# A change to a kernel

A Trainium2 kernel in Tile. Each change is traced through the code before it is run; then its result is given, and at the end why.

## The inputs

From the reference program:

~~~python
D_MODEL = 1024
BATCH = 1
SEQ = 512
DEPTH = 1
HEAD_DIM = 64
DIFF_HEADS = 8
DIFF_VDIM = 2 * HEAD_DIM
NSA_HEADS = 16
NSA_GROUPS = 4
NSA_HPG = NSA_HEADS // NSA_GROUPS
CMP_BLOCK = 32
CMP_STRIDE = 16
CMP_HIDDEN = 256
SEL_BLOCK = 64
SEL_TOP = 16
WINDOW = 512
FORCED_SCORE = 1e4
D_FF = 4 * D_MODEL
ROPE_THETA = 10000.0
EPS = 1e-6
Q_BLOCK = 128
DIFF_QK = DIFF_HEADS * 2 * HEAD_DIM
DIFF_V = DIFF_HEADS * DIFF_VDIM
NSA_Q = NSA_HEADS * HEAD_DIM
NSA_KV = NSA_GROUPS * HEAD_DIM
NSA_GATE = NSA_HEADS * 3
MERGE_GATE = 2 * D_MODEL
COLUMN_SPLITS = (DIFF_QK, DIFF_QK, DIFF_V, NSA_Q, NSA_KV, NSA_KV, NSA_KV, NSA_KV, NSA_KV, NSA_KV, NSA_GATE, MERGE_GATE)
D_IN = DIFF_QK * 2 + DIFF_V + NSA_Q + 6 * NSA_KV + NSA_GATE + MERGE_GATE
DEPTH_2 = 2
N_HEADS_A = D_MODEL // HEAD_DIM
WIDTH_A = N_HEADS_A * HEAD_DIM
N_Q_HEADS_B = D_MODEL // HEAD_DIM
N_KV_HEADS_B = 4
GROUP_B = N_Q_HEADS_B // N_KV_HEADS_B
WIDTH_B = N_Q_HEADS_B * HEAD_DIM
WINDOW_2 = 128
def setup_inputs(seed=0):
    out = dict(first_inputs(seed))
    for name, value in second_inputs(seed + 1).items():
        if name != "x":
            out[name + "_2"] = value
    return out
def setup_inputs(seed=0):
    import zlib
    import numpy as np
    out = dict(_drawn_inputs(seed))
    spreads = {}
    factors = {'ln_mix_g': 3.172,
     'diff_q_norm_g': 5.131,
     'diff_k_norm_g': 6.444,
     'diff_lambda_q1': 8.0,
     'diff_lambda_k2': 3.293,
     'diff_subln_g': 5.649,
     'nsa_q_norm_g': 8.0,
     'nsa_k_norm_g': 8.0,
     'cmp_pos_k': 8.0,
     'cmp_pos_v': 3.539,
     'ln_mlp_g': 3.121,
     'norm_a_g_2': 8.0,
     'b_forget_2': 8.0,
     'qnorm_a_g_2': 8.0,
     'knorm_a_g_2': 8.0,
     'kv_norm_g_2': 8.0,
     'knorm_b_g_2': 8.0,
     'norm_b_g_2': 8.0,
     'qnorm_b_g_2': 8.0,
     'sinks_2': 55.136}
    for name, (base, spread) in spreads.items():
        noise = np.random.default_rng([zlib.crc32(name.encode()), seed]).standard_normal(out[name].shape)
        drawn = base * np.exp(spread * noise) if base else spread * noise
        out[name] = __import__('jax').numpy.asarray(drawn.astype(out[name].dtype))
    for name, factor in factors.items():
        out[name] = (out[name] * factor).astype(out[name].dtype)
    return out
~~~

## The kernel

This version passes the check below. Parts that the changes do not touch are left out, as marked.

~~~python
import math
from contextlib import ExitStack
import numpy as np
import concourse.bass as bass
import concourse.tile as tile
from concourse import mybir
from concourse._compat import with_exitstack
F32 = mybir.dt.float32
F32R = mybir.dt.float32r
I32 = mybir.dt.int32
AF = mybir.ActivationFunctionType
ALU = mybir.AluOpType
AX = mybir.AxisListType
P = 128
S = 512
D = 1024
NT = 4
EPS = 1e-6
BIG = 1e30
def _const_layout():
    off, cur = {}, 0
    for name, n in (("ident", 128), ("mc", 512), ("mcmp", 128), ("cos", 128), ("sin", 128),
                    ("cosc", 32), ("sinc", 32), ("ms", 256), ("invf", 8), ("u", 512)):
        off[name] = (cur, n)
        cur += n
    return off, cur
# ... lines 27 to 29 left out
    def put(name, a):
        o, w = off[name]
        c[:, o:o + w] = np.asarray(a, np.float32).reshape(P, w)
# ... lines 33 to 54 left out
    return c
def two_pi_parts(n=7, bits=8):
    from fractions import Fraction
    pi = Fraction(314159265358979323846264338327950288419716939937510582097494, 10 ** 59)
    rest, out = 2 * pi, []
    for _ in range(n):
        e = math.floor(math.log2(float(rest)))
        q = Fraction(2) ** (e - bits + 1)
        v = (rest // q) * q
        out.append(float(v))
        rest -= v
    return out
class Net:
    def __init__(self, ctx, tc, a, cst, out):
        self.tc, self.nc, self.a, self.out = tc, tc.nc, a, out
        nc = self.nc
        psum = bass.MemoryType.PSUM
        self.cp = ctx.enter_context(tc.tile_pool(name="cp", bufs=1))
        self.sp = ctx.enter_context(tc.tile_pool(name="sp", bufs=1))
        self.pp = ctx.enter_context(tc.tile_pool(name="pp", bufs=1, space=psum))
        self.dp = ctx.enter_context(tc.tile_pool(name="dp", bufs=1, space=bass.MemoryType.DRAM))
        self.n = 0
        self.cst_dram = cst
        self.c_off, _ = _const_layout()
        w = self.c_off["cos"][0]
        ct = self.cp.tile([P, w], F32, name="consts")
        nc.scalar.dma_start(ct, cst[:, :w])
        self.c = {k: ct[:, o:o + n] for k, (o, n) in self.c_off.items() if o < w}
        self.ident = self.c["ident"]
        self.mhalf = self.cp.tile([P, 16], F32, name="mhalf")
        nc.gpsimd.memset(self.mhalf, -0.5)
    BUFS = dict(b8=10, q4=4, wh=3, wr=2, xk=3, T3=3, T2=3, T01=3, p0=1, p1=3, st=5, nw=5, tab=3, sm=10, s16=30)
    PBUFS = dict(dn=3, s=2, tp=2, pv=1)
    def t(self, tag, shape, dt=F32):
        self.n += 1
        return self.sp.tile(shape, dt, tag=tag, name=f"{tag}_{self.n}", bufs=self.BUFS[tag])
    def ps(self, tag, shape):
        self.n += 1
        return self.pp.tile(shape, F32, tag=tag, name=f"ps{tag}_{self.n}", bufs=self.PBUFS[tag])
    def const(self, tag, first, last):
        o, (p, n) = self.c_off[first][0], self.c_off[last]
        v = self.t(tag, [P, p + n - o])
        self.nc.scalar.dma_start(v, self.cst_dram[:, o:p + n])
        return {k: v[:, a - o:a - o + m] for k, (a, m) in self.c_off.items() if o <= a <= p}
    def dram(self, name, shape):
        return self.dp.tile(shape, F32, name=name)
    def sm(self, n, dt=F32):
        return self.t("sm" if n > 16 else "s16", [P, n], dt)
    def vec(self, name, ap):
        n = ap.shape[-1]
        v = self.sm(n)
        self.nc.sync.dma_start(v, ap.partition_broadcast(P))
        return v
    def split(self, hi, lo, x):
        self.nc.scalar.copy(hi, x)
        self.nc.vector.tensor_sub(lo, x, hi.bitcast(F32))
    def split_scaled(self, hi, lo, x, s):
        self.nc.scalar.mul(hi, x, s)
        self.nc.vector.scalar_tensor_tensor(lo, x, s, hi.bitcast(F32), op0=ALU.mult, op1=ALU.subtract)
    def weights(self, w, nk, cols, gain=None, k0=0):
        nc = self.nc
        n = sum(c[1] for c in cols)
        per = 4 if n <= 256 else 3
        res = []
        k = 0
        while k < nk:
            m = min(per, nk - k)
            u = self.t("wh", [P, 2, m, n], F32R)
            hi, lo = u[:, 0], u[:, 1]
            raw = self.t("wr", [P, m, n])
            o = 0
            for c0, cn in cols:
                nc.sync.dma_start(
                    raw[:, :, o:o + cn],
                    w[(k0 + k) * P:(k0 + k + m) * P, c0:c0 + cn].rearrange("(c p) n -> p c n", p=P))
                o += cn
            if gain is None:
                nc.scalar.copy(hi, raw)
                nc.vector.tensor_sub(lo, raw, hi.bitcast(F32))
            else:
                for i in range(m):
                    g = gain[:, k0 + k + i:k0 + k + i + 1]
                    nc.scalar.mul(hi[:, i], raw[:, i], g)
                    nc.vector.scalar_tensor_tensor(lo[:, i], raw[:, i], g, hi[:, i].bitcast(F32),
                                                   op0=ALU.mult, op1=ALU.subtract)
            res.append([(hi[:, i], lo[:, i]) for i in range(m)])
            k += m
        return res
    def mm3(self, ps, left, right, start, stop):
        nc = self.nc
        (lh, ll), (rh, rl) = left, right
        nc.tensor.matmul(ps, lh, rh, start=start, stop=False)
        nc.tensor.matmul(ps, lh, rl, start=False, stop=False)
        nc.tensor.matmul(ps, ll, rh, start=False, stop=stop)
    def dense_tok(self, x, w, n, evac, single=False):
        nk = sum(len(u) for u in w)
        cut = lambda v, t: tuple(a[:, t * P:(t + 1) * P] for a in v)
        if single or n > 256:
            for t in range(NT):
                ps = self.ps("dn", [P, 1, n])
                k = 0
                for u in w:
                    for wk in u:
                        self.mm3(ps[:, 0], cut(x[k], t), wk, k == 0, k == nk - 1)
                        k += 1
                evac(ps, t, 1)
            return
        pss = [self.ps("dn", [P, 2, n]) for _ in range(2)]
        k0 = 0
        for u in w:
            last = k0 + len(u) == nk
            for t in range(NT):
                for i, wk in enumerate(u):
                    self.mm3(pss[t // 2][:, t % 2], cut(x[k0 + i], t), wk, k0 + i == 0 and t % 2 == 0,
                             last and i == len(u) - 1 and t % 2 == 1)
                if last and t % 2 == 1:
                    evac(pss[t // 2], t - 1, 2)
            k0 += len(u)
    def dense_feat(self, x, w, m, evac, halves=False):
        nk = sum(len(u) for u in w)
        cut = lambda v, j: tuple(a[:, j * P:(j + 1) * P] for a in v)
        pss = [self.ps("dn", [P, S]) for _ in range(m)]
        if halves:
            for h in range(2):
                for j in range(m):
                    k = 0
                    for u in w:
                        for wk in u:
                            self.mm3(pss[j][:, h * 256:(h + 1) * 256], cut(wk, j),
                                     tuple(v[:, h * 256:(h + 1) * 256] for v in x[k]), k == 0, k == nk - 1)
                            k += 1
                    if h == 1:
                        evac(j, pss[j])
            return
        k0 = 0
        for u in w:
            last = k0 + len(u) == nk
            for j in range(m):
                for i, wk in enumerate(u):
                    self.mm3(pss[j], cut(wk, j), x[k0 + i], k0 + i == 0, last and i == len(u) - 1)
                if last:
                    evac(j, pss[j])
            k0 += len(u)
    def rstd(self, ss, n, w, eps=None):
        nc = self.nc
        v = self.sm(w)
        if eps is None:
            nc.gpsimd.tensor_scalar(v, ss, 1.0 / n, EPS, op0=ALU.mult, op1=ALU.add)
        else:
            nc.vector.scalar_tensor_tensor(v, ss, 1.0 / n, eps, op0=ALU.mult, op1=ALU.add)
        r = self.sm(w)
        nc.gpsimd.tensor_tensor(r, v, self.mhalf[:, :w], op=ALU.pow)
        return r
    def feat_tiles(self):
        tl = [[self.t("b8", [P, 4, S], F32R) for _ in range(2)] for _ in range(2)]
        return tl, [(tl[0][k // 4][:, k % 4, :], tl[1][k // 4][:, k % 4, :]) for k in range(8)]
    def sumsq(self, x, acc):
        j = self.t("nw", [P, 512])
        n = x.shape[-1]
        self.nc.scalar.activation(j[:, :n], x, AF.Square, accum_out=acc)
# ... lines 215 to 228 left out
    def gain_row(self, ap):
        g = self.t("p0", [P, D])
        self.nc.sync.dma_start(g, ap.partition_broadcast(P))
        return g
    def rope_tab(self, gvec, scale, cos, sin, nt):
        nc = self.nc
        tab = self.t("tab", [P, 2, nt, 64]) if nt > 1 else self.cp.tile([P, 2, nt, 64], F32, name="tabc")
# ... lines 236 to 247 left out
    def head_norm(self, ps, nh):
        nc = self.nc
        v = ps.rearrange("p (h d) -> p h d", d=64)
        sq = self.t("nw", [P, nh, 64])
        nc.scalar.activation(sq.rearrange("p h d -> p (h d)"), ps, AF.Square)
        ss = self.sm(nh)
        nc.vector.tensor_reduce(ss, sq, axis=AX.X, op=ALU.add)
        return v, self.rstd(ss, 64, nh)
    def qk_rope(self, ps, tab, t0, nt, dst):
        nc = self.nc
        v, r = self.head_norm(ps.rearrange("p t n -> p (t n)"), nt * 4)
# ... lines 259 to 271 left out
        nc.vector.tensor_tensor(dst.rearrange("p t (h d) -> p t h d", d=64), y, u, op=ALU.add)
    def q_stacks(self, src, gain=None):
        nc = self.nc
        ps = self.ps("tp", [P, S])
        for t in range(NT):
            nc.tensor.transpose(ps[:, t * P:(t + 1) * P], src(t), self.ident)
        out = []
        for h in range(2):
            st = self.t("st", [P, S], F32R)
            a, b = slice(64 * h, 64 * h + 64), slice(64 - 64 * h, 128 - 64 * h)
            if gain is None:
                nc.scalar.copy(st[a], ps[a])
                nc.vector.tensor_sub(st[b], ps[a], st[a].bitcast(F32))
            else:
                nc.scalar.mul(st[a], ps[a], gain[a])
                nc.vector.scalar_tensor_tensor(st[b], ps[a], gain[a], st[a].bitcast(F32),
                                               op0=ALU.mult, op1=ALU.subtract)
            out.append(st)
        return out
    def k_stacks(self, src):
        nc = self.nc
        ps = self.ps("tp", [P, S])
        for t in range(NT):
            nc.tensor.transpose(ps[:, t * P:(t + 1) * P], src(t), self.ident)
        out = []
        for h in range(2):
            xk = self.t("xk", [P, 2, S], F32R)
            a, b = slice(64 * h, 64 * h + 64), slice(64 - 64 * h, 128 - 64 * h)
            self.split(xk[a, 0], xk[a, 1], ps[a])
            nc.sync.dma_start(xk[b].bitcast(F32), xk[a].bitcast(F32))
            out.append((xk[:, 0], xk[:, 1]))
        return out
    def etiles(self):
        e01 = self.t("T01", [P, 384])
        e2 = self.t("T2", [P, 384])
        e3 = self.t("T3", [P, 512])
        return [e01[:, 0:128], e01[:, 128:384], e2, e3]
    def scores(self, q, k, e, st, extra=None):
        nc = self.nc
        kh, kl = k
        for t in range(NT - 1, -1, -1):
# ... lines 313 to 316 left out
            nc.tensor.matmul(ps[:, :n], qt, kl[:, :n], start=False, stop=(extra is None))
            if extra is not None:
                fq, fk = extra
                nc.tensor.matmul(ps[:, :n], fq[:, t * P:(t + 1) * P], fk[:, :n], start=False, stop=True)
            nc.vector.tensor_tensor_reduce(e[t], ps[:, :n], self.c["mc"][:, S - n:], 1.0, 3e38,
                                           ALU.add, ALU.min, st[:, t:t + 1])
            nc.scalar.activation(e[t], e[t], AF.Exp, bias=st[:, t:t + 1], scale=-1.0,
                                 accum_out=st[:, 4 + t:5 + t])
    def scale_rows(self, e, r):
        for t in range(NT):
            self.nc.gpsimd.tensor_scalar(e[t], e[t], r[:, t:t + 1], 1.0, op0=ALU.mult, op1=ALU.mult)
    def p_transposed(self, e):
        nc = self.nc
        res = []
        for js in ((0,), (1,), (2, 3)):
            n = sum(4 - j for j in js) * P
            ps = self.ps("tp", [P, S])
            o = 0
            at = []
            for j in js:
                at.append((o, (4 - j) * P))
                for t in range(j, NT):
                    nc.tensor.transpose(ps[:, o:o + P], e[t][:, j * P:(j + 1) * P], self.ident)
                    o += P
            pt = self.t("p0" if js == (0,) else "p1", [P, 2, n], F32R)
            self.split(pt[:, 0], pt[:, 1], ps[:, :n])
            res += [(pt[:, 0, a:a + w], pt[:, 1, a:a + w]) for a, w in at]
        return res
    def pv(self, ov, pt, vs, start, stop):
        nc = self.nc
        for j in range(NT):
            for i in range(2):
                nc.tensor.matmul(ov[:, j * P:], vs(j), pt[j][i], start=(start and j == 0 and i == 0),
                                 stop=(stop and j == NT - 1 and i == 1))
    def o_merge(self, y, ov, h):
        nc = self.nc
        a, b = slice(64 * h, 64 * h + 64), slice(64 - 64 * h, 128 - 64 * h)
        tmp = self.t("nw", [P, S])
        nc.scalar.copy(tmp[a], ov[b])
        nc.vector.tensor_add(y[a], ov[a], tmp[a])
    def recip_rows(self, st, gate=None, extra=None):
        nc = self.nc
        r = self.sm(4)
        nc.vector.reciprocal(r, st[:, 4:8])
        if gate is not None:
            nc.vector.tensor_tensor(r, r, gate, op=ALU.mult)
        return r
    def load_x(self):
        x = self.a["x"]
        xs = []
        for i in range(2):
            xt = self.t("b8", [P, 2, D])
            for j in range(2):
                self.nc.sync.dma_start(xt[:, j], x[0, (2 * i + j) * P:(2 * i + j + 1) * P, :])
                xs.append(xt[:, j])
        return xs
    def norm_all(self, xs, g):
        tl, x = self.feat_tiles()
        for t in range(NT):
            ss = self.sm(2)
            for h in range(2):
                self.sumsq(xs[t][:, h * 512:(h + 1) * 512], ss[:, h:h + 1])
            s1 = self.sm(1)
            self.nc.vector.tensor_tensor(s1, ss[:, 0:1], ss[:, 1:2], op=ALU.add)
            self.norm_tile(tl, t, xs[t], s1, g)
        return x
    def sigm2(self, ps):
        th = self.t("nw", [P, S])
        self.nc.scalar.activation(th, ps, AF.Tanh, scale=0.5)
        return th
    def diff_setup(self):
# ... lines 388 to 399 left out
        nl = self.cp.tile([P, 1], F32, name="neglam")
# ... lines 401 to 403 left out
        sg = self.cp.tile([P, 1], F32, name="subln")
# ... lines 405 to 407 left out
    def diff_inproj(self, p):
        a = self.a
        w = a["w_in"][0]
        qk = [self.t("q4", [P, NT, 256]) for _ in range(2)]
        for i, c0 in ((1, 1024), (0, 0)):
            wt = self.weights(w, 8, [(c0 + 256 * p, 256)])
            self.dense_tok(self.h, wt, 256, lambda ps, t0, nt: self.qk_rope(
                ps, self.dtab[i], t0, nt, qk[i][:, t0:t0 + nt]))
        vs = self.t("b8", [P, NT, 2, 2, 128], F32R)
        wt = self.weights(w, 8, [(2048 + 256 * p, 256)])
        self.dense_tok(self.h, wt, 256, lambda ps, t0, nt: self.split(
            vs[:, t0:t0 + nt, :, 0, :], vs[:, t0:t0 + nt, :, 1, :],
            ps.rearrange("p t (h e) -> p t h e", e=128)))
        return qk, vs
    def diff_head(self, qk, vs, hh, dst):
# ... lines 423 to 426 left out
        for c in range(2):
            e, st = self.etiles(), self.sm(8)
            self.scores(q[c], ks[c], e, st)
            es.append(e)
            sts.append(st)
        r = self.recip_rows(sts[1])
        cf = self.sm(4)
        nc.vector.scalar_tensor_tensor(cf, sts[0][:, 4:8], self.neglam, r, op0=ALU.mult, op1=ALU.mult)
        for t in range(NT):
            nc.vector.scalar_tensor_tensor(es[0][t], es[1][t], cf[:, t:t + 1], es[0][t],
                                           op0=ALU.mult, op1=ALU.add)
        pt = self.p_transposed(es[0])
        o = self.t("nw", [P, NT, 128])
        for tp in range(2):
            po = self.ps("pv", [P, 2, 2, 128])
            for i in range(2):
                t = tp * 2 + i
                dst_ps = po[:, i].rearrange("p c e -> p (c e)")
                for j in range(t + 1):
                    rhs = vs[:, j, hh].rearrange("p c e -> p (c e)")
                    for part in range(2):
                        nc.tensor.matmul(dst_ps, pt[j][part][:, (t - j) * P:(t - j + 1) * P], rhs,
                                         start=(j == 0 and part == 0), stop=(j == t and part == 1))
            osl = o[:, tp * 2:tp * 2 + 2]
            nc.scalar.copy(osl, po[:, :, 0])
            nc.vector.tensor_add(osl, osl, po[:, :, 1])
        sq = self.t("nw", [P, NT, 128])
        nc.scalar.activation(sq, o, AF.Square)
        ss = self.sm(4)
        nc.vector.tensor_reduce(ss, sq, axis=AX.X, op=ALU.add)
        le = self.sm(4)
        nc.vector.scalar_tensor_tensor(le, sts[0][:, 4:8], EPS, sts[0][:, 4:8], op0=ALU.mult, op1=ALU.mult)
        r = self.rstd(ss, 128, 4, eps=le)
        nc.vector.tensor_tensor(o, o, r.unsqueeze(2).to_broadcast([P, NT, 128]), op=ALU.mult)
        ps = self.ps("tp", [P, S])
        for t in range(NT):
            nc.tensor.transpose(ps[:, t * P:(t + 1) * P], o[:, t], self.ident)
        self.split_scaled(dst[0], dst[1], ps, self.subln)
    def y_store(self, small=()):
        tiles = {}
        def get(k):
            if k in small:
                if k not in tiles:
                    tiles[k] = self.t("q4", [P, 1, 2, S], F32R)
                v = tiles[k][:, 0]
            else:
                if k // 2 * 2 not in tiles:
                    tiles[k // 2 * 2] = self.t("b8", [P, 2, 2, S], F32R)
                v = tiles[k // 2 * 2][:, k % 2]
            return v[:, 0], v[:, 1]
        return get
    def nsa_cmp_in(self):
# ... lines 479 to 481 left out
        for i in range(2):
            wt = self.weights(self.a["w_in"][0], 8, [(4096 + 256 * i, 256)])
            def ev(ps, t0, nt):
                s = self.t("nw", [P, nt, 256])
                nc.scalar.copy(s, ps)
                nc.sync.dma_start(
                    kc[t0 * P:(t0 + nt) * P, 256 * i:256 * i + 256].rearrange("(t p) n -> p t n", p=P), s)
            self.dense_tok(self.h, wt, 256, ev)
        self.ng = self.cp.tile([P, NT, 48], F32, name="ng")
        self.nk = [self.t("q4", [P, NT, 2, 2, 64]) for _ in range(2)]
        self.nvs = []
    def nsa_kv(self, i):
# ... lines 494 to 497 left out
        wt = self.weights(w, 8, cols)
        def ev(ps, t0, nt):
            if i == 0:
                nc.scalar.activation(ng[:, t0:t0 + nt], ps[:, :, 256:304], AF.Tanh, scale=0.5)
                nc.vector.tensor_scalar(ng[:, t0:t0 + nt], ng[:, t0:t0 + nt], 0.5, 0.5, op0=ALU.mult, op1=ALU.add)
            self.qk_rope(ps[:, :, 0:256], self.ntab[1 + i], t0, nt, [v[:, t0:t0 + nt, :, i] for v in self.nk])
        self.dense_tok(self.h, wt, sum(c[1] for c in cols), ev)
        self.nvs.append(self.v_inproj(w, c0 + 256))
    def v_inproj(self, w, c0, gain=None, x=None):
        vs = self.t("b8", [P, NT, 4, 2, 64], F32R)
        wt = self.weights(w, 8, [(c0, 256)], gain=gain)
        self.dense_tok(x or self.h, wt, 256, lambda ps, t0, nt: self.split(
            vs[:, t0:t0 + nt, :, 0, :], vs[:, t0:t0 + nt, :, 1, :],
            ps.rearrange("p t (h e) -> p t h e", e=64)))
        return vs
    def compress(self, i, pos, w1, w2):
        nc = self.nc
        kbs = []
        for half in range(2):
            kb = self.t("q4", [P, 16, 64])
            nc.gpsimd.memset(kb, 0.0)
            for g in range(4):
                src = self.kcvc[16 * half:, 256 * i + g * 64:256 * i + g * 64 + 64]
                nc.sync.dma_start(kb[g * 32:g * 32 + 31],
                                  bass.AP(src.tensor, src.offset, [[16 * 512, 31], [512, 16], [1, 64]]))
            kbs.append(kb.rearrange("p l d -> p (l d)"))
        pn = self.t("nw", [P, 128])
        nc.sync.dma_start(pn[:16], pos.rearrange("(a b) d -> a (b d)", b=2))
        pp = self.ps("tp", [P, S])
        nc.tensor.transpose(pp[:, :16], pn[:16], self.ident[:16, :16])
        pT = self.sm(16)
        nc.scalar.copy(pT, pp[:, :16])
        wt = self.weights(w1, 16, [(0, 256)])
        ps = self.ps("dn", [P, 256])
        for b in range(4):
            tp = self.ps("tp", [P, 4, P])
            for c in range(4):
                k = (b * 4 + c) % 8
                nc.tensor.transpose(tp[:, c], kbs[b // 2][:, k * P:(k + 1) * P], self.ident)
            y = self.t("nw", [P, 4, P])
            nc.vector.tensor_tensor(y, tp, pT[:, b * 4:b * 4 + 4].unsqueeze(2).to_broadcast([P, 4, P]), op=ALU.add)
            bt = self.t("p0", [P, 2, 4, P], F32R)
            self.split(bt[:, 0], bt[:, 1], y)
            for c in range(4):
                self.mm3(ps, (bt[:, 0, c], bt[:, 1, c]), wt[b][c], b == 0 and c == 0, b == 3 and c == 3)
        u = self.t("nw", [P, 256])
        nc.scalar.activation(u, ps, AF.Square)
        nc.vector.tensor_scalar(u, u, 0.044715, 1.0, op0=ALU.mult, op1=ALU.add)
        nc.vector.tensor_tensor(u, u, ps, op=ALU.mult)
        nc.scalar.activation(u, u, AF.Tanh, scale=math.sqrt(2.0 / math.pi))
        nc.vector.scalar_tensor_tensor(u, u, 1.0, ps, op0=ALU.add, op1=ALU.mult)
        nc.vector.tensor_scalar(u, u, 0.5, None, op0=ALU.mult)
        tp = self.ps("tp", [P, 2, P])
        for c in range(2):
            nc.tensor.transpose(tp[:, c], u[:, c * P:(c + 1) * P], self.ident)
        w2r = self.t("nw", [P, 2, 64])
        nc.sync.dma_start(w2r, w2.rearrange("(c p) d -> p c d", p=P))
        w2s = self.t("nw", [P, 2, 2, 64], F32R)
        self.split(w2s[:, 0], w2s[:, 1], w2r)
        return tp, w2s
    def compress_k(self):
        nc, a = self.nc, self.a
        tp, w2s = self.compress(0, a["cmp_pos_k"][0], a["cmp_k_w1"][0], a["cmp_k_w2"][0])
        hs = self.t("nw", [P, 2, 2, P], F32R)
        self.split(hs[:, 0], hs[:, 1], tp)
        ps = self.ps("dn", [P, 64])
        for k in range(2):
            self.mm3(ps, (hs[:, 0, k], hs[:, 1, k]), (w2s[:, 0, k], w2s[:, 1, k]), k == 0, k == 1)
        v, r = self.head_norm(ps, 1)
        y = self.t("nw", [P, 64])
        nc.vector.tensor_scalar(y, ps, r, None, op0=ALU.mult)
        u = self.t("nw", [P, 64])
        tab = self.ntabc
        nc.vector.tensor_tensor(u[:, 0:32], y[:, 32:64], tab[:, 1, 0, 0:32], op=ALU.mult)
        nc.vector.tensor_tensor(u[:, 32:64], y[:, 0:32], tab[:, 1, 0, 32:64], op=ALU.mult)
        nc.vector.tensor_tensor(y, y, tab[:, 0, 0], op=ALU.mult)
        nc.vector.tensor_tensor(y, y, u, op=ALU.add)
        kps = self.ps("tp", [P, P])
        nc.tensor.transpose(kps[:64], y, self.ident)
        kc = self.cp.tile([P, 2, P], F32R, name="kcmp")
# ... lines 578 to 580 left out
    def compress_v(self):
        nc, a = self.nc, self.a
        tp, w2s = self.compress(1, a["cmp_pos_v"][0], a["cmp_v_w1"][0], a["cmp_v_w2"][0])
        vc = self.cp.tile([P, 4, 2, 64], F32R, name="vcmp")
        ps = self.ps("dn", [P, 4, 64])
        hv = tp.rearrange("p c (g n) -> p c g n", n=32)
        hr = [self.t("q4", [P, 2, 4, 4, 32], F32R) for _ in range(2)]
        for c in range(2):
            src = hv[:, c].unsqueeze(2).to_broadcast([P, 4, 4, 32])
            self.split(hr[0][:, c], hr[1][:, c], src)
        for g in range(4):
            for k in range(2):
                self.mm3(ps[:, g], tuple(v[:, k, g].rearrange("p a b -> p (a b)") for v in hr),
                         (w2s[:, 0, k], w2s[:, 1, k]), k == 0, k == 1)
        self.split(vc[:, :, 0], vc[:, :, 1], ps)
        self.vcmp = vc
    def nsa_q(self, g):
        nq = self.t("q4", [P, NT, 256])
        wt = self.weights(self.a["w_in"][0], 8, [(3072 + 256 * g, 256)])
        self.dense_tok(self.h, wt, 256, lambda ps, t0, nt: self.qk_rope(
            ps, self.ntab[0], t0, nt, nq[:, t0:t0 + nt]))
        return nq
    def nsa_group(self, g, nq, ystore):
        nc = self.nc
        qs = []
        for p in range(2):
            qs += self.q_stacks(lambda t: nq[:, t, p * 128:(p + 1) * 128])
        sc = self.ps("s", [P, NT, 4, 32])
        for hh in range(4):
            for t in range(NT):
                qt = qs[hh][:, t * P:(t + 1) * P]
                for i in range(2):
                    nc.tensor.matmul(sc[:, t, hh], qt, self.kcmp[:, i, g * 32:(g + 1) * 32],
                                     start=(i == 0), stop=(i == 1))
        tt = self.t("nw", [P, NT, 4, 32])
        mb = self.c["mcmp"].rearrange("p (t n) -> p t n", n=32).unsqueeze(2).to_broadcast([P, NT, 4, 32])
        nc.vector.tensor_tensor(tt, sc, mb, op=ALU.add)
        t3 = tt.rearrange("p t h n -> p (t h) n")
        mt = self.sm(16)
        nc.vector.tensor_reduce(mt, t3, axis=AX.X, op=ALU.min)
        nc.vector.tensor_scalar(mt, mt, BIG * 0.1, None, op0=ALU.min)
        bc = lambda v: v.unsqueeze(2).to_broadcast([P, 16, 32])
        nc.vector.tensor_tensor(t3, t3, bc(mt), op=ALU.subtract)
        nc.scalar.activation(t3, t3, AF.Exp, scale=-1.0)
        l = self.sm(16)
        nc.vector.tensor_reduce(l, t3, axis=AX.X, op=ALU.add)
        nc.vector.tensor_scalar(l, l, 1e-30, None, op0=ALU.max)
        nc.vector.reciprocal(l, l)
        gv = self.ng.rearrange("p t (h c) -> p t h c", c=3)
        nc.vector.tensor_tensor(l.rearrange("p (t h) -> p t h", h=4), l.rearrange("p (t h) -> p t h", h=4),
                                gv[:, :, 4 * g:4 * g + 4, 0], op=ALU.mult)
        nc.vector.tensor_tensor(t3, t3, bc(l), op=ALU.mult)
        tp = self.ps("tp", [P, S])
        for t in range(NT):
            nc.tensor.transpose(tp[:, t * P:(t + 1) * P], tt[:, t].rearrange("p h n -> p (h n)"), self.ident)
        pc = self.t("xk", [P, 2, S], F32R)
        self.split(pc[:, 0], pc[:, 1], tp)
        ks = self.k_stacks(lambda t: self.nk[g // 2][:, t, g % 2].rearrange("p b d -> p (b d)"))
        for p in range(2):
            y = self.t("nw", [P, S])
            for h in range(2):
                hh = 2 * p + h
                pts = []
                for b in range(2):
                    e, st = self.etiles(), self.sm(8)
                    self.scores(qs[hh], ks[b], e, st)
                    r = self.recip_rows(st, gate=gv[:, :, 4 * g + hh, 1 + b])
                    self.scale_rows(e, r)
                    pts.append(self.p_transposed(e))
                ov = self.ps("pv", [P, S])
                rows = slice(32 * hh, 32 * hh + 32)
                vcg = self.vcmp[rows, g].rearrange("p c d -> p (c d)")
                for i in range(2):
                    nc.tensor.matmul(ov, vcg, pc[rows, i], start=(i == 0), stop=False)
                for b in range(2):
                    self.pv(ov, pts[b], lambda j: self.nvs[b][:, j, g].rearrange("p c d -> p (c d)"),
                            False, b == 1)
                self.o_merge(y, ov, h)
            hi, lo = ystore(2 * g + p)
            self.split(hi, lo, y)
    def block1_mix(self):
        nc, a = self.nc, self.a
# ... lines 663 to 699 left out
            def ev_p(j, ps):
                s = self.t("nw", [P, S])
                nc.scalar.copy(s, ps)
                nc.sync.dma_start(pd[2 * c + j], s)
            self.dense_feat(ydl, wp, 2, ev_p)
        def gate(i, c):
            wg = self.weights(a["w_in"][0], 8, [(5680 + 1024 * i + 256 * c, 256)])
            self.dense_feat(self.h, wg, 2, lambda j, ps: nc.sync.dma_start(ths[i][2 * c + j], self.sigm2(ps)))
# ... lines 708 to 718 left out
            def ev(j, ps):
                k = 2 * c + j
                th = [self.t("nw", [P, S]) for _ in range(2)]
                for i in range(2):
                    nc.sync.dma_start(th[i], ths[i][k])
                pr = self.t("nw", [P, S])
                nc.sync.dma_start(pr, pd[k])
                nc.vector.scalar_tensor_tensor(pr, th[0], 1.0, pr, op0=ALU.add, op1=ALU.mult)
                nc.vector.scalar_tensor_tensor(th[1], th[1], 1.0, ps, op0=ALU.add, op1=ALU.mult)
                th = th[1]
                nc.vector.tensor_tensor(th, th, pr, op=ALU.add)
                self.split_scaled(mt[k][0], mt[k][1], th, 0.5)
# ... lines 731 to 741 left out
            def ev(ps, t0, nt):
                x = xt[t0 // 2][:, t0 % 2:t0 % 2 + nt, 256 * c:256 * c + 256]
                nc.vector.tensor_add(x, x, ps)
                for i in range(nt):
                    t = t0 + i
                    self.sumsq(x[:, i], ss[:, t * 4 + c:t * 4 + c + 1])
                    if c == 3:
                        s1 = self.sm(1)
                        nc.vector.tensor_reduce(s1, ss[:, t * 4:t * 4 + 4], axis=AX.X, op=ALU.add)
                        evac_last(t, xt[t // 2][:, t % 2], s1)
# ... lines 752 to 760 left out
                def ev(j, ps):
                    hi, lo = act(2 * c + j)
                    r = self.t("nw", [P, S])
                    nc.scalar.activation(r, ps, AF.Relu)
                    nc.vector.tensor_tensor(r, r, ps, op=ALU.mult)
                    self.split(hi, lo, r)
# ... lines 767 to 770 left out
                def ev(ps, t0, nt):
                    x = xt[t0 // 2][:, t0 % 2:t0 % 2 + nt, 256 * c:256 * c + 256]
                    nc.vector.tensor_add(x, x, ps)
                    if qt < 3:
                        return
                    for i in range(nt):
                        t = t0 + i
                        self.sumsq(x[:, i], ss[:, t * 4 + c:t * 4 + c + 1])
                        if c == 3:
                            s1 = self.sm(1)
                            nc.vector.tensor_reduce(s1, ss[:, t * 4:t * 4 + 4], axis=AX.X, op=ALU.add)
                            evac_last(t, xt[t // 2][:, t % 2], s1)
# ... lines 783 to 792 left out
            def ev(ps, t0, nt):
                if f:
                    nc.vector.tensor_tensor(fl[:, t0], ps[:, 0, 256:272], self.bf, op=ALU.add)
                if nt == 1:
                    src = ps[:, 0, 0:256]
                else:
                    src = ps.rearrange("p t n -> p (t n)")
                v, r = self.head_norm(src, nt * 4)
                nc.vector.tensor_tensor(qk[i][:, t0:t0 + nt].rearrange("p t (h d) -> p (t h) d", d=64), v,
                                        r.unsqueeze(2).to_broadcast([P, nt * 4, 64]), op=ALU.mult)
# ... lines 803 to 806 left out
    def fox_decay(self, fl):
# ... lines 808 to 810 left out
        W = 64
# ... lines 812 to 819 left out
        d = self.sm(W)
        nc.vector.scalar_tensor_tensor(d, u1, -1.0, e, op0=ALU.add, op1=ALU.subtract)
        nc.vector.reciprocal(u1, u1)
        nc.vector.tensor_tensor(d, d, u1, op=ALU.mult)
        nc.vector.tensor_tensor(ln, ln, d, op=ALU.subtract)
        nc.vector.scalar_tensor_tensor(ln, x, 0.0, ln, op0=ALU.min, op1=ALU.subtract)
        lf = ln.rearrange("p (t h) -> p t h", h=16)
        ps = self.ps("tp", [P, S])
# ... lines 828 to 831 left out
        cc = self.t("nw", [P, S])
        nc.scalar.copy(cc[:16], ps[:16])
        one = self.t("nw", [P, S])
        nc.vector.memset(one[:16], 1.0)
        for i in range(3):
            nc.sync.dma_start(dq[:, i], one[:16])
            nc.sync.dma_start(dk[:, 3 + i], one[:16])
            part = self.t("nw", [P, S], F32R)
            nc.scalar.copy(part[:16], cc[:16])
            pf = part.bitcast(F32)
            nc.sync.dma_start(dk[:, i], pf[:16])
            neg = self.t("nw", [P, S], F32R)
            nc.scalar.mul(neg[:16], pf[:16], -1.0)
            nc.sync.dma_start(dq[:, 3 + i], neg[:16].bitcast(F32))
            if i < 2:
                nc.vector.tensor_sub(cc[:16], cc[:16], pf[:16])
        self.foxq, self.foxk = dq, dk
    def fox_group(self, gi, qk, vs, ystore):
        nc, a = self.nc, self.a
        fq = self.t("st", [P, S], F32R)
        fk = self.t("st", [P, S], F32R)
        for b in range(4):
            nc.sync.dma_start(fq[32 * b:32 * b + 6].bitcast(F32), self.foxq[4 * gi + b])
            nc.sync.dma_start(fk[32 * b:32 * b + 6].bitcast(F32), self.foxk[4 * gi + b])
        sg = self.gate_chunks(self.h, a["w_in_a_2"][0], 3088 + 256 * gi)
        for p in range(2):
            qs = self.q_stacks(lambda t: qk[0][:, t, p * 128:(p + 1) * 128], gain=self.gqk)
            ks = self.k_stacks(lambda t: qk[1][:, t, p * 128:(p + 1) * 128])
            y = self.t("nw", [P, S])
            for h in range(2):
                hh = 2 * p + h
                e, st = self.etiles(), self.sm(8)
                rows = slice(32 * hh, 32 * hh + 6)
                self.scores(qs[h], ks[h], e, st, extra=(fq[rows], fk[rows]))
                self.scale_rows(e, self.recip_rows(st))
                pt = self.p_transposed(e)
                ov = self.ps("pv", [P, S])
                self.pv(ov, pt, lambda j: vs[:, j, hh].rearrange("p c d -> p (c d)"), True, True)
                self.o_merge(y, ov, h)
            nc.vector.tensor_tensor(y, y, sg[p], op=ALU.mult)
            hi, lo = ystore(2 * gi + p)
            self.split_scaled(hi, lo, y, 0.5)
    def gate_chunks(self, x, w, c0, gain=None):
        nc = self.nc
        wt = self.weights(w, 8, [(c0, 256)], gain=gain)
        res = []
        def ev(j, ps):
            g = self.t("st", [P, S])
            nc.scalar.activation(g, ps, AF.Tanh, scale=0.5)
            nc.vector.scalar_tensor_tensor(g, g, 1.0, ps, op0=ALU.add, op1=ALU.mult)
            res.append(g)
        self.dense_feat(x, wt, 2, ev)
        return res
    def fox(self):
        nc, a = self.nc, self.a
        self.bf = self.vec("bforget", a["b_forget_2"][0])
        gq = self.cp.tile([P, 2], F32, name="foxg")
# ... lines 889 to 891 left out
        gqk = self.cp.tile([P, 1], F32, name="foxgqk")
        nc.vector.scalar_tensor_tensor(gqk, gq[:, 0:1], -0.125, gq[:, 1:2], op0=ALU.mult, op1=ALU.mult)
        self.gqk = gqk
        fl = self.cp.tile([P, NT, 16], F32, name="fl")
# ... lines 896 to 903 left out
    def rope2_setup(self):
# ... lines 905 to 909 left out
        W = 32
# ... lines 911 to 932 left out
        res = []
        for nme, gsrc, sc in (("q", a["qnorm_b_g_2"][0], -0.125), ("k", a["knorm_b_g_2"], 1.0)):
# ... lines 935 to 944 left out
            res.append((tc_, ts_))
        self.tab2 = res
    def qk_rope2(self, ps, tab, t0, nt, dst):
        nc = self.nc
        v, r = self.head_norm(ps.rearrange("p t n -> p (t n)"), nt * 4)
        y = self.t("nw", [P, nt, 4, 64])
        nc.vector.tensor_tensor(y.rearrange("p t h d -> p (t h) d"), v,
                                r.unsqueeze(2).to_broadcast([P, nt * 4, 64]), op=ALU.mult)
        bc = lambda tb, lo, hi: tb[:, t0:t0 + nt, lo:hi].unsqueeze(2).to_broadcast([P, nt, 4, hi - lo])
        u = self.t("nw", [P, nt, 4, 16])
        nc.vector.tensor_tensor(u[:, :, :, 0:8], y[:, :, :, 8:16], bc(tab[1], 0, 8), op=ALU.mult)
        nc.vector.tensor_tensor(u[:, :, :, 8:16], y[:, :, :, 0:8], bc(tab[1], 8, 16), op=ALU.mult)
        d = dst.rearrange("p t (h d) -> p t h d", d=64)
        nc.vector.tensor_tensor(d, y, bc(tab[0], 0, 64), op=ALU.mult)
        nc.vector.tensor_tensor(d[:, :, :, 0:16], d[:, :, :, 0:16], u, op=ALU.add)
    def swa_setup(self):
        nc, a = self.nc, self.a
        self.c.update(self.const("tab", "ms", "invf"))
        self.rope2_setup()
        self.sink = self.vec("sinks", a["sinks_2"][0])
        self.nsink = self.cp.tile([P, 16], F32, name="nsink")
        nc.vector.tensor_scalar(self.nsink, self.sink, -1.0, None, op0=ALU.mult)
        gk = self.cp.tile([P, 8], F32, name="gkv")
        nc.sync.dma_start(gk, a["kv_norm_g_2"].rearrange("(c p) -> p c", p=P))
        gb = self.cp.tile([P, 8], F32, name="gb")
        nc.sync.dma_start(gb, a["norm_b_g_2"][0].rearrange("(c p) -> p c", p=P))
        self.gkv, self.gb = gk, gb
    def swa_group(self, gi, q, kk, vs, ystore):
        nc, a = self.nc, self.a
        if gi % 2 == 0:
            self.swk = self.k_stacks(lambda t: kk[:, t, gi * 64:gi * 64 + 128])
        kh, kl = self.swk[gi % 2]
        sg = self.gate_chunks(self.h, a["w_in_b_2"][0], 1024 + 256 * gi, gain=self.gb)
        vsf = lambda j: vs[:, j, gi].rearrange("p c d -> p (c d)")
        for p in range(2):
            qs = self.q_stacks(lambda t: q[:, t, p * 128:(p + 1) * 128])
            y = self.t("nw", [P, S])
            for h in range(2):
                hd = 4 * gi + 2 * p + h
                e3 = self.t("T3", [P, 2, 256])
                e2 = self.t("T2", [P, 384])
                e = [e2[:, 0:128], e2[:, 128:384], e3[:, 0], e3[:, 1]]
                st = self.sm(8)
                for t in range(NT):
                    k0 = max(0, t - 1) * P
                    n = (t + 1) * P - k0
                    ps = self.ps("s", [P, S])
                    qt = qs[h][:, t * P:(t + 1) * P]
                    nc.tensor.matmul(ps[:, :n], qt, kh[:, k0:k0 + n], start=True, stop=False)
                    nc.tensor.matmul(ps[:, :n], qt, kl[:, k0:k0 + n], start=False, stop=True)
                    nc.vector.tensor_tensor_reduce(e[t], ps[:, :n], self.c["ms"][:, 256 - n:], 1.0,
                                                   self.nsink[:, hd:hd + 1], ALU.add, ALU.min, st[:, t:t + 1])
                    nc.scalar.activation(e[t], e[t], AF.Exp, bias=st[:, t:t + 1], scale=-1.0,
                                         accum_out=st[:, 4 + t:5 + t])
# ... lines 999 to 1005 left out
                for js in ((0, 1), (2, 3)):
                    n = sum(2 if j < 3 else 1 for j in js) * P
                    ps = self.ps("tp", [P, S])
                    o = 0
                    at = []
                    for j in js:
                        w = 0
                        for t in (j, j + 1):
                            if t < NT:
                                src = e[t][:, 0:128] if t == j + 1 or t == 0 else e[t][:, 128:256]
                                nc.tensor.transpose(ps[:, o + w:o + w + P], src, self.ident)
                                w += P
# ... lines 1018 to 1035 left out
        wt = self.weights(a["w_kv_2"], 8, [(0, 256)], gain=self.gkv)
# ... lines 1037 to 1040 left out
        def inq(gi):
            q = self.t("q4", [P, NT, 256])
            wt = self.weights(a["w_in_b_2"][0], 8, [(256 * gi, 256)], gain=self.gb)
            self.dense_tok(self.h, wt, 256, lambda ps, t0, nt: self.qk_rope2(
                ps, self.tab2[0], t0, nt, q[:, t0:t0 + nt]))
            return q
# ... lines 1047 to 1052 left out
    def run(self):
# ... lines 1054 to 1061 left out
        st2 = {}
        def last(t, x, ss):
            if not st2:
                st2["f"] = self.feat_tiles()
            nc.sync.dma_start(xd[t * P:(t + 1) * P, :], x)
            self.norm_tile(st2["f"][0], t, x, ss, g2)
# ... lines 1068 to 1071 left out
        def last3(t, x, ss):
            if not st3:
                st3["f"] = self.feat_tiles()
            self.norm_tile(st3["f"][0], t, x, ss, None)
        self.swa_setup()
        xd2 = self.dram("xmid2", [S, D])
        def last3b(t, x, ss):
            nc.sync.dma_start(xd2[t * P:(t + 1) * P, :], x)
            last3(t, x, ss)
# ... lines 1081 to 1084 left out
    def final(self, yl, xd2):
        nc, a = self.nc, self.a
        xt = [self.t("b8", [P, 2, D]) for _ in range(2)]
        for i in range(2):
            for j in range(2):
                nc.sync.dma_start(xt[i][:, j], xd2[(2 * i + j) * P:(2 * i + j + 1) * P, :])
        for c in range(4):
            wt = self.weights(a["w_out_b_2"][0], 8, [(256 * c, 256)])
            def ev(ps, t0, nt):
                x = xt[t0 // 2][:, t0 % 2:t0 % 2 + nt, 256 * c:256 * c + 256]
                nc.vector.tensor_add(x, x, ps)
                nc.sync.dma_start(
                    self.out[0, t0 * P:(t0 + nt) * P, 256 * c:256 * c + 256].rearrange("(t p) n -> p t n", p=P), x)
            self.dense_tok(yl, wt, 256, ev)
@with_exitstack
def tile_net(ctx, tc, args, cst, out):
    Net(ctx, tc, args, cst, out).run()
def kernel(**inputs):
    import concourse.bacc as bacc
    from concourse.bass_utils import run_bass_kernel_spmd
    nc = bacc.Bacc("TRN2", target_bir_lowering=False, num_devices=1)
    arrays, args = {}, {}
    for name, v in inputs.items():
        v = np.ascontiguousarray(v)
        arrays[f"in_{name}_dram"] = v
        args[name] = nc.dram_tensor(f"in_{name}_dram", v.shape, mybir.dt.from_np(v.dtype), kind="ExternalInput").ap()
    c = make_consts()
    arrays["in_consts_dram"] = c
    cst = nc.dram_tensor("in_consts_dram", c.shape, F32, kind="ExternalInput").ap()
    out = nc.dram_tensor("out_0_dram", (1, S, D), F32, kind="ExternalOutput").ap()
    with tile.TileContext(nc) as tc:
        tile_net(tc, args, cst, out)
    r = run_bass_kernel_spmd(nc, [arrays], core_ids=[0])
    return r.results[0]["out_0_dram"]
~~~

## The check

Each version is built for the chip and then run in the instruction-level simulator with its race detector on. The run must end, and the outputs must be finite and agree with the reference within bounds. A version can fail by a data race, a semaphore race, a deadlock, NaN or inf, wrong values, a read of memory that it has not written, or a refusal by the build. The simulator fills memory that was never written with NaN and refuses most reads of bytes that still belong to an earlier tile. Tile gives a tile its slot at its first write; tiles of one tag take their slots in the order in which the code first writes them, while other ready work may be reordered; a deadlock over slots is found when the kernel is built.

## Change 1, to the kernel above

~~~diff
--- before.py
+++ after.py
@@ -64,6 +64,7 @@
         out.append(float(v))
         rest -= v
     return out
+TCKW = dict(schedule_with_timeline_sim=True)
 class Net:
     def __init__(self, ctx, tc, a, cst, out):
         self.tc, self.nc, self.a, self.out = tc, tc.nc, a, out
@@ -83,7 +84,7 @@
         self.ident = self.c["ident"]
         self.mhalf = self.cp.tile([P, 16], F32, name="mhalf")
         nc.gpsimd.memset(self.mhalf, -0.5)
-    BUFS = dict(b8=10, q4=4, wh=3, wr=2, xk=3, T3=3, T2=3, T01=3, p0=1, p1=3, st=5, nw=5, tab=3, sm=10, s16=30)
+    BUFS = dict(b8=10, q4=4, wh=3, wr=2, xk=3, T3=3, T2=3, T01=3, p0=1, p1=3, st=4, nw=4, oy=3, tab=3, sm=8, s16=30)
     PBUFS = dict(dn=3, s=2, tp=2, pv=1)
     def t(self, tag, shape, dt=F32):
         self.n += 1
@@ -351,9 +352,8 @@
     def o_merge(self, y, ov, h):
         nc = self.nc
         a, b = slice(64 * h, 64 * h + 64), slice(64 - 64 * h, 128 - 64 * h)
-        tmp = self.t("nw", [P, S])
-        nc.scalar.copy(tmp[a], ov[b])
-        nc.vector.tensor_add(y[a], ov[a], tmp[a])
+        nc.scalar.copy(y[a], ov[b])
+        nc.vector.tensor_add(y[a], y[a], ov[a])
     def recip_rows(self, st, gate=None, extra=None):
         nc = self.nc
         r = self.sm(4)
@@ -436,7 +436,7 @@
             nc.vector.scalar_tensor_tensor(es[0][t], es[1][t], cf[:, t:t + 1], es[0][t],
                                            op0=ALU.mult, op1=ALU.add)
         pt = self.p_transposed(es[0])
-        o = self.t("nw", [P, NT, 128])
+        o = self.t("oy", [P, NT, 128])
         for tp in range(2):
             po = self.ps("pv", [P, 2, 2, 128])
             for i in range(2):
@@ -450,7 +450,7 @@
             osl = o[:, tp * 2:tp * 2 + 2]
             nc.scalar.copy(osl, po[:, :, 0])
             nc.vector.tensor_add(osl, osl, po[:, :, 1])
-        sq = self.t("nw", [P, NT, 128])
+        sq = self.t("oy", [P, NT, 128])
         nc.scalar.activation(sq, o, AF.Square)
         ss = self.sm(4)
         nc.vector.tensor_reduce(ss, sq, axis=AX.X, op=ALU.add)
@@ -612,7 +612,7 @@
                 for i in range(2):
                     nc.tensor.matmul(sc[:, t, hh], qt, self.kcmp[:, i, g * 32:(g + 1) * 32],
                                      start=(i == 0), stop=(i == 1))
-        tt = self.t("nw", [P, NT, 4, 32])
+        tt = self.t("oy", [P, NT, 4, 32])
         mb = self.c["mcmp"].rearrange("p (t n) -> p t n", n=32).unsqueeze(2).to_broadcast([P, NT, 4, 32])
         nc.vector.tensor_tensor(tt, sc, mb, op=ALU.add)
         t3 = tt.rearrange("p t h n -> p (t h) n")
@@ -637,7 +637,7 @@
         self.split(pc[:, 0], pc[:, 1], tp)
         ks = self.k_stacks(lambda t: self.nk[g // 2][:, t, g % 2].rearrange("p b d -> p (b d)"))
         for p in range(2):
-            y = self.t("nw", [P, S])
+            y = self.t("oy", [P, S])
             for h in range(2):
                 hh = 2 * p + h
                 pts = []
@@ -857,7 +857,7 @@
         for p in range(2):
             qs = self.q_stacks(lambda t: qk[0][:, t, p * 128:(p + 1) * 128], gain=self.gqk)
             ks = self.k_stacks(lambda t: qk[1][:, t, p * 128:(p + 1) * 128])
-            y = self.t("nw", [P, S])
+            y = self.t("oy", [P, S])
             for h in range(2):
                 hh = 2 * p + h
                 e, st = self.etiles(), self.sm(8)
@@ -978,7 +978,7 @@
         vsf = lambda j: vs[:, j, gi].rearrange("p c d -> p (c d)")
         for p in range(2):
             qs = self.q_stacks(lambda t: q[:, t, p * 128:(p + 1) * 128])
-            y = self.t("nw", [P, S])
+            y = self.t("oy", [P, S])
             for h in range(2):
                 hd = 4 * gi + 2 * p + h
                 e3 = self.t("T3", [P, 2, 256])
@@ -1112,7 +1112,7 @@
     arrays["in_consts_dram"] = c
     cst = nc.dram_tensor("in_consts_dram", c.shape, F32, kind="ExternalInput").ap()
     out = nc.dram_tensor("out_0_dram", (1, S, D), F32, kind="ExternalOutput").ap()
-    with tile.TileContext(nc) as tc:
+    with tile.TileContext(nc, **TCKW) as tc:
         tile_net(tc, args, cst, out)
     r = run_bass_kernel_spmd(nc, [arrays], core_ids=[0])
     return r.results[0]["out_0_dram"]
~~~

### Trace

1. Hunks in order.
 - `TCKW = dict(schedule_with_timeline_sim=True)`: a new module name, used only in the last hunk.
 - `BUFS`: st 5 to 4, nw 5 to 4, sm 10 to 8, new tag oy=3. Other tags are unchanged. PSUM counts are unchanged.
 - `o_merge`: the nw tile `tmp` goes; `y[a]` takes the copy of `ov[b]`, then adds `ov[a]`.
 - `diff_head`: `o` and `sq` move from nw to oy.
 - `nsa_group`: `tt` and `y` move from nw to oy.
 - `fox_group` and `swa_group`: `y` moves from nw to oy.
 - `kernel`: `TileContext(nc, **TCKW)`.

2. `TCKW` is bound at module level before `kernel` runs, so the name resolves. What the option does inside the builder cannot be read from the kernel. No semaphore or wait is written by hand, so the option changes scheduling order at most. Nothing is concluded from it.

3. `o_merge`, h=0: a = 0..63, b = 64..127. `nc.scalar.copy(y[a], ov[b])` writes y rows 0..63 from ov rows 64..127, then `nc.vector.tensor_add(y[a], y[a], ov[a])` reads the same rows and ov rows 0..63. h=1: a = 64..127, b = 0..63. All 128 rows of y are written before the later `split` or gate multiply reads them. The vector add has one PSUM input, which is within the limit of one tensor from PSUM. The ScalarE write followed by the VectorE read is a tracked dependency on y. The old code shifted partitions in the same way through `tmp`. The sum is unchanged, so the values hold.

4. Tag oy, 3 slots of 2048 bytes. In `diff_head`, o and sq are live together: 2 slots, with sq gone after the reduce and o gone after the transposes. In `nsa_group`, tt lives until the four transposes, then y(p=0) and y(p=1) follow, and each y ends at its split. In `fox_group` and `swa_group`, one y is live per p. No path needs more than 3 tiles at once, and each wait is for a tile whose last reader needs no later oy tile. The printed lines leave no cycle on oy.

5. Tag nw, 4 slots. Merge `ev` in `block1_mix`: th[0], th[1] and pr make 3. `qk_rope2`: sq ends at the reduce, then y and u. `fox_decay`, i=0: cc, one, part and neg make 4. For i=1 a new part needs a slot; `one` leaves after its DMAs at i=0 (and takes its last reads at i=2). Does `one` hold its slot until i=2? It does: `nc.sync.dma_start(dq[:, i], one[:16])` runs for i = 0, 1, 2. cc also stays. That leaves 2 slots for part and neg. part(1) can take the slot of part(0), whose last readers are the `neg` multiply, its DMA and the `tensor_sub` on cc; none of these waits for part(1). neg(1) follows neg(0) likewise. Four suffice there.

6. `compress_k`: w2s is held, hs is held until the last `mm3`, then sq, y and u. At `sq`, w2s and hs are already finished or finishing, since the matmuls that read them come before `head_norm`. `compress` holds pn, then the y tiles, u, w2r and w2s, each with a short life. No cycle is seen.

7. Tag sm, 8 slots, for widths above 16. The uses in `fox_decay` (W=64) and `rope2_setup` (W=32) are partly left out, so the count of live tiles cannot be formed. This stays open and carries no weight.

8. Tag st, 5 to 4. `swa_group` first: `sg = self.gate_chunks(...)` holds 2 g tiles, and `q_stacks` for p=0 takes 2, which makes 4. For p=1 two more are first written. qs(0)[0] ends after head 0's scores, and qs(0)[1] after head 1's. Both free without anything from p=1. The printed part of `swa_group` fits in 4.

9. `nsa_group`: `qs += self.q_stacks(...)` twice gives 4 stacks, first written as slots 1 to 4 while older st tiles end. All four fit together, and the `sc` loop over hh needs all four before the heads start. With exactly 4 slots this closes.

10. `fox_group`, first writes in code order:
 - `fq = self.t("st", [P, S], F32R)`, first written by `nc.sync.dma_start(fq[32 * b:...])`: slot 1.
 - `fk`: slot 2.
 - `gate_chunks` with `g = self.t("st", [P, S])`, written by the Tanh activation for j=0: slot 3.
 - j=1: slot 4.
 - `q_stacks(...)` for p=0, `st = self.t("st", [P, S], F32R)`, first written by `nc.scalar.mul(st[a], ps[a], gain[a])`: a fifth tile.

11. Can any of the first four be released before that fifth first write? The last readers are:
 - fq and fk: `self.scores(qs[h], ks[h], e, st, extra=(fq[rows], fk[rows]))`, for hh = 0, 1, 2, 3. The last is at p=1, h=1. Even hh=0 takes qs[0] first.
 - sg[0]: `nc.vector.tensor_tensor(y, y, sg[p], op=ALU.mult)` at p=0, after both heads' `o_merge`, hence after scores on qs[0] and qs[1].
 - sg[1]: the same line at p=1.
 Every one of the four releases depends on an instruction that reads a stack in qs. The stack qs[0] cannot be written without a slot. The cycle is: qs[0] waits for a slot of st, the slot waits for fq, fk, sg[0] or sg[1], and these wait for scores on qs[0].

12. Could reordering avoid it? Tiles of one tag are first written in code order, so qs[0] cannot take a slot ahead of fk or g. Releases do not depend on engine timing, so no schedule and no timeline option removes the cycle.

13. Does the same count fit the passing version with 5? fq, fk, sg[0], sg[1] and qs[0] use 5. qs[1] waits for qs[0], which ends after head 0's scores. While it waits, the `tp` PSUM tile of `q_stacks` stays held, since qs[1] still reads it, so one of two tp slots is left. That one serves `k_stacks` and then `p_transposed` of head 0. Head 0's scores need qs[0] and ks[0] but not qs[1], so qs[0] is released. Five is exactly the minimum, and 4 is one short.

14. Space: st and nw give back 2 × 2048 bytes, sm gives back 2 × 256 at the widest printed width (64 fp32), and oy adds 3 × 2048. The net growth is 1536 bytes. The sp tags sum as b8 81920, q4 16384, wh 24576, wr 8192, xk 12288, T3 6144, T2 4608, T01 4608, p0 4096, p1 9216, st 8192, nw 8192, oy 6144, tab 6144, sm 2048, s16 1920: 204672 bytes. The printed cp tiles add roughly 7.9 KB (consts 3072, vcmp 2048, kcmp 1024, ng 768, tabc 512, fl 256, small ones). The Trainium skill's SBUF page gives about 208 KiB usable, 212992 bytes. The total is close below that, and some cp tiles and tag widths may be in left-out lines, so it cannot be settled. It remains a secondary risk of refusal.

15. Weighing: the arithmetic of `o_merge` and the moved oy tiles hold. The slot cycle on st in `fox_group` is certain on every schedule. It should be found when the kernel is built, before any run. The space total is only a possibility, and sm is unseen. The forecast is a deadlock over the slots of st at the fifth first write in the first `fox_group`.

Verdict before the run: it deadlocks (chance of passing: 3 in 100).

### Result

The version deadlocked.

~~~text
DeadlockException: Deadlock detected!
Tile st_1975_12490 (needed by I-12491, InstActivation from kernel.py::287) is waiting for a slot of tag 'st' of pool 'sp' (bufs=4); all of that tag's slots are held by st_1964_12409, st_1965_12410, st_1972_12467, st_1973_12482.
Tile wh_2086_13070 (needed by I-13073, InstTensorCopy from kernel.py::133) is waiting for a slot of tag 'wh' of pool 'sp' (bufs=3); all of that tag's slots are held by wh_2069_12938, wh_2071_12943, wh_2084_13065.
Tile psdn_2074_12949 (needed by I-12974, InstMatmult from kernel.py::147) is waiting for a slot of tag 'dn' of pool 'pp' (bufs=3); all of that tag's slots are held by psdn_2059_12822, psdn_2060_12823, psdn_2073_12948.
Tile wr_2095_13193 (needed by I-13194, InstDMACopy from kernel.py::128) is waiting for a slot of tag 'wr' of pool 'sp' (bufs=2); all of that tag's slots are held by wr_2087_13071, wr_2093_13188.
If the tiles on a line above must be live at the same time, raise bufs= for their tag or give some of them another tag.
  line 1115, in kernel: with tile.TileContext(nc, **TCKW) as tc:
~~~

## Trying a fix

Steps 10 and 11 found this fault: st_1975 at I-12491 is the fifth tile, and st_1964, st_1965, st_1972 and st_1973 are fq, fk and both gates. The repair restores st=5. Setting oy=2 pays its 2048 bytes; diff_head needs two oy tiles.

~~~diff
--- before.py
+++ after.py
@@ -85,5 +85,5 @@
         self.mhalf = self.cp.tile([P, 16], F32, name="mhalf")
         nc.gpsimd.memset(self.mhalf, -0.5)
-    BUFS = dict(b8=10, q4=4, wh=3, wr=2, xk=3, T3=3, T2=3, T01=3, p0=1, p1=3, st=4, nw=4, oy=3, tab=3, sm=8, s16=30)
+    BUFS = dict(b8=10, q4=4, wh=3, wr=2, xk=3, T3=3, T2=3, T01=3, p0=1, p1=3, st=5, nw=4, oy=2, tab=3, sm=8, s16=30)
     PBUFS = dict(dn=3, s=2, tp=2, pv=1)
     def t(self, tag, shape, dt=F32):
~~~

With st=5, qs[0] gets a slot, head 0 runs and frees it for qs[1]. Two oy slots hold o and sq together, and each tt or y ends without needing a later oy tile. The sp total stays 204672 bytes, 1536 above the passing kernel; with about 8000 in cp it lies barely under about 208 KiB. A refusal for space is the main risk, then sm=8 or nw=4 in left-out lines of the second half. A pass is more likely. Chance of passing: 71 in 100.

The patched version passed the check.

The run confirms that `st=5` with `oy=2`, `nw=4` and `sm=8` builds and passes; the patched version was not run on a chip. The patch removes the slot cycle. It gives up the cut of `st` and the third `oy` slot. `st=5` with `oy=3` was not run, so the need for `oy=2` is not proven.

## Why change 1 failed

Tile's slot rule decides the case: tiles of one tag are first written in code order, and a slot comes free only after its tile's last use, read or write. When every holder's last reader depends on the next tile of the tag, no order of the instructions helps. In the kernel before the change, `st=5` gave `qs[0]` a slot. The `wh`, `dn` and `wr` lines are likely later work piled up behind this wait; the patched version left those three counts alone and passed.

On a chip. The build stops while the instructions are being ordered, so no program exists and nothing reaches a chip.

The trace in hindsight. Steps 10 and 11 decided it. Step 13's count of five agrees with the kernel before the change and with the patched version, which both pass.

Step 5 has one false phrase, "`one` leaves after its DMAs at i=0"; its last reads are at i=2, as the step then says, and its count of 4 stands.

Step 14's total recounts to 204672 bytes, and the patched version has the same total, since one slot of 2048 bytes moved from `oy` to `st`. It was built and passed, so that sum by itself is no ground for a refusal. Step 7, resting on left-out lines, left `sm=8` open; the patched version keeps `sm=8` and `nw=4` and passes. Step 2 left the scheduling option unknown; the patched version still uses it, and the slot cycle does not rest on it.

To carry over. When `bufs` of a shared tag is lowered, count for each function the tiles of that tag first written before the earliest one can be released, including those made in helpers such as `gate_chunks` and `q_stacks`. If every holder's last reader depends on the next tile of the tag, the count must be at least one more than the holders, unless some of the tiles are given another tag or the code is rearranged so that a holder ends first.
